# Rescheduling of the DRAM weight-sum accumulations on the GpSimd queue and of the loads that depend on them

A Trainium2 kernel in raw Bass, reviewed for correctness before it was run.

## The reference

~~~python
import jax, jax.numpy as jnp
from jax import lax
import numpy as np
D_MODEL = 1024
BATCH = 1
SEQ = 512
DEPTH = 1
MIX_WIDTH = D_MODEL
N_BRANCH = 3
CONV_A_K = 3
CONF_K = 31
CHUNK = 128
SGU_HEADS = 8
SGU_HEAD_DIM = MIX_WIDTH // SGU_HEADS
D_FF = 4 * D_MODEL
EPS = 1e-6
IN_COLS = 3 * MIX_WIDTH + 2 * MIX_WIDTH + 2 * MIX_WIDTH + N_BRANCH * D_MODEL
SPLITS = tuple(int(s) for s in np.cumsum([MIX_WIDTH] * 7 + [D_MODEL] * 2))
kernel_name = "hybrid_conv_sgu_gated_block"
def rms_norm(x, g):
    xf = x.astype(jnp.float32)
    y = xf * lax.rsqrt(jnp.mean(xf * xf, axis=-1, keepdims=True) + EPS)
    return (y * g.astype(jnp.float32)).astype(x.dtype)
def layer_norm(x, g, b):
    xf = x.astype(jnp.float32)
    mu = jnp.mean(xf, axis=-1, keepdims=True)
    var = jnp.mean(jnp.square(xf - mu), axis=-1, keepdims=True)
    y = (xf - mu) * lax.rsqrt(var + EPS)
    return (y * g.astype(jnp.float32) + b.astype(jnp.float32)).astype(x.dtype)
def causal_dwconv(x, w):
    k, c = w.shape
    return lax.conv_general_dilated(
        x, w[:, None, :].astype(x.dtype), window_strides=(1,), padding=[(k - 1, 0)],
        dimension_numbers=("NWC", "WIO", "NWC"), feature_group_count=c)
def spatial_gating(u, v, ln_g, ln_b, ws, bs):
    b, s, w = v.shape
    v = layer_norm(v, ln_g, ln_b).reshape(b, s // CHUNK, CHUNK, SGU_HEADS, SGU_HEAD_DIM)
    causal = jnp.tril(jnp.ones((CHUNK, CHUNK), dtype=bool))
    ws_c = jnp.where(causal[None], ws, jnp.zeros_like(ws))
    mixed = jnp.einsum("hts,bcshd->bcthd", ws_c, v) + jnp.transpose(bs)[:, :, None]
    return u * mixed.reshape(b, s, w)
def hybrid_mixer(xn, w_in, conv_a_w, conf_dw_w, conf_dw_b, conf_ln_g, conf_ln_b,
                 sgu_ln_g, sgu_ln_b, sgu_ws, sgu_b, w_branch, w_out):
    z = xn @ w_in
    a_h, a_b, a_c, c_a, c_g, s_u, s_v, g_a, g_c, g_s = jnp.split(z, SPLITS, axis=-1)
    y_a = a_b * causal_dwconv(a_c * a_h, conv_a_w)
    y_c = causal_dwconv(c_a * jax.nn.sigmoid(c_g), conf_dw_w) + conf_dw_b
    y_c = jax.nn.silu(layer_norm(y_c, conf_ln_g, conf_ln_b))
    y_s = spatial_gating(jax.nn.gelu(s_u), jax.nn.gelu(s_v), sgu_ln_g, sgu_ln_b, sgu_ws, sgu_b)
    merged = (jax.nn.sigmoid(g_a) * (y_a @ w_branch[0])
              + jax.nn.sigmoid(g_c) * (y_c @ w_branch[1])
              + jax.nn.sigmoid(g_s) * (y_s @ w_branch[2]))
    return merged @ w_out
def setup_inputs(seed: int = 0) -> dict:
    key = jax.random.key(seed)
    ks = jax.random.split(key, 24)
    n = jax.random.normal
    f32 = jnp.float32
    def gain(k, shape):
        return 1.0 + 0.05 * n(k, shape, f32)
    return {
        "x": n(ks[0], (BATCH, SEQ, D_MODEL), f32),
        "norm_mix_pre": gain(ks[1], (DEPTH, D_MODEL)),
        "norm_mix_post": gain(ks[2], (DEPTH, D_MODEL)),
        "norm_ffn_pre": gain(ks[3], (DEPTH, D_MODEL)),
        "norm_ffn_post": gain(ks[4], (DEPTH, D_MODEL)),
        "w_in": n(ks[5], (DEPTH, D_MODEL, IN_COLS), f32) * D_MODEL ** -0.5,
        "conv_a_w": n(ks[6], (DEPTH, CONV_A_K, MIX_WIDTH), f32) * CONV_A_K ** -0.5,
        "conf_dw_w": n(ks[7], (DEPTH, CONF_K, MIX_WIDTH), f32) * CONF_K ** -0.5,
        "conf_dw_b": 0.02 * n(ks[8], (DEPTH, MIX_WIDTH), f32),
        "conf_ln_g": gain(ks[9], (DEPTH, MIX_WIDTH)),
        "conf_ln_b": 0.02 * n(ks[10], (DEPTH, MIX_WIDTH), f32),
        "sgu_ln_g": gain(ks[11], (DEPTH, MIX_WIDTH)),
        "sgu_ln_b": 0.02 * n(ks[12], (DEPTH, MIX_WIDTH), f32),
        "sgu_ws": n(ks[13], (DEPTH, SGU_HEADS, CHUNK, CHUNK), f32) * CHUNK ** -0.5,
        "sgu_b": 1.0 + 0.1 * n(ks[14], (DEPTH, SGU_HEADS, CHUNK), f32),
        "w_branch": n(ks[15], (DEPTH, N_BRANCH, MIX_WIDTH, D_MODEL), f32) * MIX_WIDTH ** -0.5,
        "w_out": n(ks[16], (DEPTH, D_MODEL, D_MODEL), f32) * D_MODEL ** -0.5,
        "w_ff1": n(ks[17], (DEPTH, D_MODEL, D_FF), f32) * D_MODEL ** -0.5,
        "w_ff2": n(ks[18], (DEPTH, D_FF, D_MODEL), f32) * D_FF ** -0.5,
    }
def reference(x, norm_mix_pre, norm_mix_post, norm_ffn_pre, norm_ffn_post, w_in, conv_a_w,
              conf_dw_w, conf_dw_b, conf_ln_g, conf_ln_b, sgu_ln_g, sgu_ln_b, sgu_ws, sgu_b,
              w_branch, w_out, w_ff1, w_ff2):
    for l in range(DEPTH):
        h = rms_norm(x, norm_mix_pre[l])
        m = hybrid_mixer(h, w_in[l], conv_a_w[l], conf_dw_w[l], conf_dw_b[l], conf_ln_g[l],
                         conf_ln_b[l], sgu_ln_g[l], sgu_ln_b[l], sgu_ws[l], sgu_b[l],
                         w_branch[l], w_out[l])
        x = x + rms_norm(m, norm_mix_post[l])
        h = rms_norm(x, norm_ffn_pre[l])
        f = jnp.square(jax.nn.relu(h @ w_ff1[l])) @ w_ff2[l]
        x = x + rms_norm(f, norm_ffn_post[l])
    return x
_drawn_inputs = setup_inputs
def setup_inputs(seed=0):
    import zlib
    import numpy as np
    out = dict(_drawn_inputs(seed))
    spreads = {}
    factors = {'conf_dw_b': 4.471,
     'conf_ln_g': 2.931,
     'conf_ln_b': 8.0,
     'sgu_ln_g': 4.687,
     'sgu_ln_b': 8.0}
    for name, (base, spread) in spreads.items():
        noise = np.random.default_rng([zlib.crc32(name.encode()), seed]).standard_normal(out[name].shape)
        drawn = base * np.exp(spread * noise) if base else spread * noise
        out[name] = __import__('jax').numpy.asarray(drawn.astype(out[name].dtype))
    for name, factor in factors.items():
        out[name] = (out[name] * factor).astype(out[name].dtype)
    return out
~~~

## The kernel before

This version passed the check below.

Parts that the change does not touch are left out, as marked.

~~~python
from contextlib import ExitStack
import concourse.bass as bass
from concourse import mybir
F32 = mybir.dt.float32
F32R = mybir.dt.float32r
ALU = mybir.AluOpType
ACT = mybir.ActivationFunctionType
P = 128
D = 1024
SEQ = 512
KT = D // P
CH = SEQ // P
HALF = D // 2
CONV_A = 3
CONF_K = 31
PAD = CONF_K - 1
QUARTERS = 4
EPS = 1e-6
ROOT_D = 32
assert ROOT_D ** 2 == D
RING = 4
RAW = 2
WARM = 10
X_LOADS = ((0,), (1,), (2, 3), (4, 5), (6, 7))
SUMSQ_BEFORE = {0: (0, 1), 1: (2, 3)}
NORMED_BEHIND = {3: (0, 1, 2, 3), 4: (4, 5, 6, 7)}
COL_A = 0
COL_CONF = COL_A + CONV_A
COL_CONF_B = COL_CONF + CONF_K
COL_LN_G = COL_CONF_B + 1
COL_LN_B = COL_LN_G + 1
COL_SGU_G = COL_LN_B + 1
COL_SGU_B = COL_SGU_G + 1
COLS = COL_SGU_B + 1
ROW_MIX_POST, ROW_FFN_PRE, ROW_FFN_POST = range(3)
U_V = 0
U_MIX = U_V + 2 * CH
PER_TILE = 6
U_GATE = U_MIX + PER_TILE * KT
U_OUT = U_GATE + 3 * 2 * KT
U_FF = U_OUT + KT
HALF_T = SEQ // 2
UP, DOWN = 0, 1
ORDER = ((1, 2, 5, 3, 6, 7, 4), (5, 1, 2, 3, 6, 7, 4))
PER_BLOCK = 2 * len(ORDER[UP])
PER_QUARTER = 2 * PER_BLOCK
UNITS = U_FF + QUARTERS * PER_QUARTER
BLOCK_UNITS = KT
SET_OF = {1: "11", 2: "12", 4: "22", 5: "22-21", 3: "21+12-11-22", 6: "21-22-11", 7: "11-21"}
X_DONE = {"11": 4, "12": 4, "22": 7, "22-21": 8, "21+12-11-22": 9, "21-22-11": 10, "11-21": 11}
H_ORDER = ("22", "22-21", "11", "12", "21+12-11-22", "21-22-11", "11-21")
H_SLOT = {"22": 4, "22-21": 0, "11-21": 0, "11": 1, "21-22-11": 1, "12": 2, "21+12-11-22": 3}
PLAIN = {1: (0, 0), 2: (1, 0), 3: (1, 1)}
SUMS = (5, 7, 6, 4)
FIRST_BLOCK = {5: (0, 0), 7: (1, 1), 6: (1, 1), 4: (1, 0)}
SECOND_BLOCK = {5: (0, 1), 7: (0, 1)}
SUM_ON_TOP = {6: 5, 4: 6}
MATRICES = 2 * QUARTERS
SLOTS = 10
SUM_BYTES = 8192
def ff_unit(q, f, product, h):
    return U_FF + q * PER_QUARTER + f * PER_BLOCK + 2 * ORDER[f].index(product) + h
def piece_of(u):
    q, n = divmod(u - U_FF, PER_QUARTER)
    f, n = divmod(n, PER_BLOCK)
    return q, f, ORDER[f][n // 2], n % 2
def ff_slot(u):
    return (u - U_FF) % SLOTS
def ff_loads(u):
    many = (u - U_FF) // SLOTS + 1
    return 16 * (U_FF // RAW + many if ff_slot(u) < RAW else many)
def block_at(f, block):
    k_half, n_half = block
# ... lines 74 to 80 left out
ON_TOP_OF = {6: 1, 7: 6, 4: 7, 3: 5}
ADDS = {1: (1, 0, 1), 2: (1, 0, 1), 5: (0, 1, -1), 3: (1, 1, -1), 6: (1, 1, -1), 7: (0, 1, -1), 4: (0, 0, 1)}
FIRST_SUMS = tuple((0, product) for product in (5, 1, 3, 4))
def is_read(q, product):
    return product != 2 or q == QUARTERS - 1
def sums_after(q, product, t):
    earlier = sum(2 * is_read(p, n) for p in range(q) for n in ORDER[DOWN])
# ... lines 88 to 91 left out
SOURCE = {"22": "22", "11": "11", "12": "12", "22-21": "22", "11-21": "21", "21-22-11": "11",
          "21+12-11-22": "12"}
FINAL = (2, 3, 0, 1)
SQUARES = ((2, 0), (3, 0), (2, 1), (3, 1), (0, 1), (1, 1), (0, 0), (1, 0))
LAST_PRODUCT = {(1, 0): 2, (1, 1): 6, (0, 1): 7, (0, 0): 4}
TAPS_OWN = (4, 4, 3, 4)
TAPS_NEXT = (3, 3)
N_OWN, N_NEXT = sum(TAPS_OWN), sum(TAPS_NEXT)
N_LATE = CONF_K - 1 - N_OWN - N_NEXT
BLOCKS = ((0, 0), (1, 0), (2, 0), (0, 1), (1, 1), (2, 1), (3, 0), (3, 1))
BLOCK_PIECES = ([(n, piece) for n in range(2) for piece in range(CH - 1)] +
# ... lines 103 to 121 left out
def build(nc, x_d, xt_d, gain_d, units_d, cols_d, rows_d, ws_d, bs_d, out_d):
    kept_d = nc.dram_tensor("mixed_kept", (SEQ, D), F32, kind="Internal").ap()
    sums_d = nc.dram_tensor("weight_sums", (MATRICES * BLOCK_UNITS, P, D), F32, kind="Internal").ap()
    with ExitStack() as ctx:
        place = {}
        def sb(name, shape, dt=F32):
            place[name] = -(-nc.sbuf_base // 32) * 32
            return ctx.enter_context(nc.sbuf_tensor(name, shape, dt))
        def over(name, shape, first, skip=0, dt=F32):
            return nc.alloc_sbuf_tensor_at(name, shape, dt, offset=place[first] + 4 * skip)
        def sem(name):
            return ctx.enter_context(nc.semaphore(name))
# ... lines 134 to 178 left out
        ps = ctx.enter_context(nc.psum_tensor("ps", [P, 8, 512], F32))
# ... lines 180 to 211 left out
        side_summed = [sem(f"side_summed{f}") for f in range(2)]
        three_summed = [sem(f"three_summed{f}") for f in range(2)]
        four_summed = [sem(f"four_summed{f}") for f in range(2)]
        x_loaded = [sem(f"x_loaded{n}") for n in range(CH)]
        x_again = sem("x_again")
# ... lines 217 to 231 left out
        w_lo_ready = sem("w_lo_ready")
        unit_done = sem("unit_done")
        consts_ready = sem("consts_ready")
        cols_scaled = sem("cols_scaled")
# ... lines 236 to 267 left out
        merged_hi = sem("merged_hi")
        merged_lo = sem("merged_lo")
        chan_sum = sem("chan_sum")
        stat_done = sem("stat_done")
        centred = sem("centred")
        squared = sem("squared")
        sq_sum = sem("sq_sum")
        var_step = sem("var_step")
        conf_rstd = sem("conf_rstd")
        scaled = sem("scaled")
        affine = sem("affine")
        silu_th = sem("silu_th")
        silu = sem("silu")
        y_c_hi = sem("y_c_hi")
        y_c_lo = sem("y_c_lo")
        block_done = sem("block_done")
        mixed_in = sem("mixed_in")
        x_copied = sem("x_copied")
        x_hi_ready = sem("x_hi_ready")
        x_lo_ready = sem("x_lo_ready")
        x_diff = sem("x_diff")
        mixed_kept = [sem(f"mixed_kept{n}") for n in range(CH)]
        back_loaded = sem("back_loaded")
        end_row_loaded = sem("end_row_loaded")
        kept = sem("kept")
        joined = sem("joined")
        rectified = sem("rectified")
        hidden = sem("hidden")
        hidden_diff = sem("hidden_diff")
        set_hi_ready = sem("set_hi_ready")
        set_lo_ready = sem("set_lo_ready")
        tile_done = sem("tile_done")
        mlp_sum = sem("mlp_sum")
        out_weighted = sem("out_weighted")
        end_root = sem("end_root")
        end_rstd = sem("end_rstd")
        out_ready = sem("out_ready")
        out_stored = sem("out_stored")
        def block_whole(engine, c, half, before, first_unit):
            if c < CH - 1:
                engine.wait_ge(block_done, before + BLOCKS.index((c, half)) + 1)
            else:
                engine.wait_ge(unit_done, first_unit + CH * (half + 1))
        block = ctx.enter_context(nc.Block())
        @block.sync
        def _(sp):
            def load(unit, slot):
                sp.dma_start(raw[:, slot, :], units_d[unit]).then_inc(raw_loaded[slot], 16)
            def x_load(c):
                sp.dma_start(resid[:, c, :], x_d[c * P:(c + 1) * P, :]).then_inc(x_loaded[c], 16)
            def xt_load(n):
                ks = X_LOADS[n]
                sp.dma_start(xt[:, ks[0]:ks[-1] + 1, :], xt_d[ks[0]:ks[-1] + 1].rearrange("k p t -> p k t")
                             ).then_inc(xt_loaded[n], 16)
            sp.dma_start(raw[:, 0, 0:HALF], units_d[0, :, 0:HALF]).then_inc(half_loaded, 16)
            sp.dma_start(raw[:, 0, HALF:], units_d[0, :, HALF:]).then_inc(raw_loaded[0], 16)
            xt_load(2)
            load(1, 1)
            xt_load(3)
            for u in range(RAW, 3 * RAW):
                sp.wait_ge(w_lo_ready, u - RAW + 1)
                load(u, u % RAW)
                if u == RAW:
                    xt_load(4)
                elif u < 2 * RAW + 1:
                    for c in range(CH // 2):
                        x_load(CH // 2 * (u - RAW - 1) + c)
            sp.dma_start(cols[:, :, :], cols_d).then_inc(cols_loaded, 16)
            with sp.Fori(3, U_FF // RAW) as i:
                for slot in range(RAW):
                    sp.wait_ge(w_lo_ready, i * RAW + (slot - RAW + 1))
                    load(i * RAW + slot, slot)
            def ff_load(u):
                q, f, product, h = piece_of(u)
                slot = ff_slot(u)
                if u - U_FF >= SLOTS:
                    sp.wait_ge(w_lo_ready, u - SLOTS + 1)
                elif slot < 2:
                    sp.wait_ge(w_lo_ready, u - RAW + 1)
                elif slot < 4:
                    sp.wait_ge(spatial_done, KT)
                    sp.wait_ge(a_step, 3 * KT)
                    sp.wait_ge(s_step, 3 * KT)
                elif slot < 6:
                    sp.wait_ge(y_c_lo, KT)
                elif slot < 8:
                    sp.wait_ge(mixed_in, 4 * CH)
                else:
                    sp.wait_ge(mixed_kept[CH - 2 + h], 16)
                    sp.wait_ge(sumsq_ready, 4 * CH)
                if product in PLAIN:
                    src = units_d[U_FF + (2 * q + f) * BLOCK_UNITS + block_at(f, PLAIN[product]) + h]
                else:
                    src = sums_d[(2 * q + f) * BLOCK_UNITS + sum_at(product) + h]
                sp.dma_start(slots[slot], src).then_inc(raw_loaded[slot], 16)
            for n in range(4):
                ff_load(U_FF + n)
            for f in range(2):
                sp.wait_ge(two_summed[f], 16 * QUARTERS)
                sp.wait_ge(side_summed[f], 16 * QUARTERS)
                sp.wait_ge(three_summed[f], 16 * QUARTERS)
                sp.wait_ge(four_summed[f], 16 * QUARTERS)
            for n in range(4, 6):
                ff_load(U_FF + n)
            for c in range(CH):
                if c == CH - 1:
                    for n in range(6, 8):
                        ff_load(U_FF + n)
                sp.wait_ge(mixed_in, 4 * c + 4)
                sp.dma_start(kept_d[c * P:(c + 1) * P, :], resid[:, c, :]).then_inc(mixed_kept[c], 16)
            for u in range(U_FF + 8, UNITS):
                ff_load(u)
            sp.wait_ge(unit_done, ff_unit(QUARTERS - 1, UP, 4, 1) + 1)
            for c in range(CH):
                sp.wait_ge(mixed_kept[c], 16)
            sp.dma_start(end_row, rows_d[ROW_FFN_POST:ROW_FFN_POST + 1, :].to_broadcast([P, D])
                         ).then_inc(end_row_loaded, 16)
            sp.dma_start(back[:, :, :], kept_d.rearrange("(c p) n -> p c n", p=P)).then_inc(back_loaded, 16)
            for n, c in enumerate(FINAL):
                for half in range(2):
                    sp.wait_ge(out_ready, 2 * n + half + 1)
                    w = slice(half * HALF, (half + 1) * HALF)
                    sp.dma_start(out_d[c * P:(c + 1) * P, w], by_token[:, c, w]).then_inc(out_stored, 16)
            sp.wait_ge(out_stored, 16 * 2 * CH)
        @block.gpsimd
        def _(pool):
            nc.gpsimd.memset(power[:, :], -0.5).then_inc(consts_ready, 1)
            nc.gpsimd.memset(ident[:, :], 0.0).then_inc(consts_ready, 1)
            nc.gpsimd.memset(mean_of[:, :], 1.0 / D).then_inc(consts_ready, 1)
            nc.gpsimd.memset(ones[:, :].bitcast(F32), 1.0).then_inc(consts_ready, 1)
            pool.wait_ge(consts_ready, 4)
            nc.gpsimd.affine_select(out=ident[:, :], in_=ident[:, :], compare_op=ALU.not_equal,
                                    fill=1.0, base=0, pattern=[[-1, P]],
                                    channel_multiplier=1).then_inc(consts_ready, 1)
            steps = 0
            def inverse_rms(n, column, second=None):
                nonlocal steps
                pool.wait_ge(sumsq_ready, max(column, second or 0) + 1)
                other = 0.0 if second is None else sumsq[:, second:second + 1]
                nc.gpsimd.tensor_scalar(meansq[:, n:n + 1], sumsq[:, column:column + 1], other, EPS,
                                        ALU.add, ALU.add).then_inc(meansq_step, 1)
                steps += 1
                pool.wait_ge(meansq_step, steps)
                nc.gpsimd.tensor_tensor(rstd[:, n:n + 1], meansq[:, n:n + 1], power[:, 0:1],
                                        ALU.pow).then_inc(rstd_ready, 1)
            for c in range(CH):
                inverse_rms(c, c)
            def load_spatial(j, slot):
                pool.dma_start(ws_raw[:, slot, :], ws_d[j]).then_inc(spatial_loaded[slot], 16)
                pool.dma_start(bs_row[:, slot, :],
                               bs_d[j:j + 1, :].to_broadcast([P, P])).then_inc(spatial_loaded[slot], 16)
            def mask_spatial(slot, loads):
                pool.wait_ge(spatial_loaded[slot], loads)
                nc.gpsimd.affine_select(out=ws_raw[:, slot, :], in_=ws_raw[:, slot, :],
                                        compare_op=ALU.is_ge, fill=0.0, base=0, pattern=[[1, P]],
                                        channel_multiplier=-1).then_inc(ws_masked, 1)
            for j in range(2):
                load_spatial(j, j)
            pool.wait_ge(bn_ready, 3 * CH)
            nc.gpsimd.tensor_scalar(v_rstd[:, 0, :], mv[:, :, 1], 1.0, EPS, ALU.mult,
                                    ALU.add).then_inc(v_rstd_ready, 1)
            pool.wait_ge(v_rstd_ready, 1)
            nc.gpsimd.tensor_tensor(v_rstd[:, 1, :], v_rstd[:, 0, :], power[:, :],
                                    ALU.pow).then_inc(v_rstd_ready, 1)
            def sum_of(m, product):
                at = m * BLOCK_UNITS + sum_at(product)
                return sums_d[at:at + 2].rearrange("h p n -> (h p) n")
            def two_blocks(m, product, summed):
                q, f = divmod(m, 2)
                copies = len(SUMS) * (q + 1 if product == 5 else QUARTERS)
                pool.wait_ge(first_copied[f], 16 * copies)
                at = U_FF + m * BLOCK_UNITS + block_at(f, SECOND_BLOCK[product])
                pool.dma_start(sum_of(m, product), units_d[at:at + 2].rearrange("h p n -> (h p) n"),
                               accum_op=ALU.add, max_dma_last_dim=SUM_BYTES).then_inc(summed[f], 16)
            def three_blocks(m):
                f = m % 2
                pool.wait_ge(two_summed[f], 16 * QUARTERS)
                pool.dma_start(sum_of(m, 6), sum_of(m, 5), accum_op=ALU.add,
                               max_dma_last_dim=SUM_BYTES).then_inc(three_summed[f], 16)
            def four_blocks(m):
                f = m % 2
                pool.wait_ge(three_summed[f], 16 * QUARTERS)
                pool.dma_start(sum_of(m, 4), sum_of(m, 6), accum_op=ALU.add,
                               max_dma_last_dim=SUM_BYTES).then_inc(four_summed[f], 16)
            for j in range(KT):
                if j >= 2:
                    pool.wait_ge(s_step, 3 * (j - 1))
                    load_spatial(j, j % 2)
                mask_spatial(j % 2, 32 * (j // 2 + 1))
                if j:
                    two_blocks(j - 1, 5, two_summed)
            two_blocks(MATRICES - 1, 5, two_summed)
            for j in range(KT):
                two_blocks(j, 7, side_summed)
                three_blocks(j)
                pool.wait_ge(conf_tap, KT * (N_OWN + N_NEXT) + N_LATE * (j + 1))
                if j == 0:
                    pool.wait_ge(s_step, 3 * KT)
                    nc.gpsimd.tensor_copy(u_act[:, :], conf[:, j, :]).then_inc(chan_sum, 1)
                else:
                    pool.wait_ge(chan_sum, j)
                    nc.gpsimd.tensor_tensor(u_act[:, :], u_act[:, :], conf[:, j, :],
                                            ALU.add).then_inc(chan_sum, 1)
            for j in range(1, KT):
                pool.wait_ge(squared, j + 1)
                if j > 1:
                    pool.wait_ge(sq_sum, j - 1)
                nc.gpsimd.tensor_tensor(nrm[:, 0, :], nrm[:, 0, :], nrm[:, j, :],
                                        ALU.add).then_inc(sq_sum, 1)
            for m in range(MATRICES):
                four_blocks(m)
            for c in range(CH):
                inverse_rms(CH + 2 * c, CH + 3 * c, CH + 3 * c + 1)
                inverse_rms(CH + 2 * c + 1, CH + 3 * c + 2)
            for n, c in enumerate(FINAL):
                first = min(SQUARES.index((c, half)) for half in range(2))
                pool.wait_ge(sumsq_ready, 4 * CH + first + 1)
                nc.gpsimd.tensor_scalar(meansq[:, 3 * CH + n:3 * CH + n + 1],
                                        sumsq[:, 4 * CH + first:4 * CH + first + 1], EPS, 0.0,
                                        ALU.add, ALU.add).then_inc(meansq_step, 1)
        @block.scalar
        def _(act):
            def copy_hi(dst, src, scale=1.0):
                return nc.scalar.activation(dst, src, ACT.Copy, scale=scale)
            def split_hi(u, into=None, free=True):
                act.wait_ge(raw_loaded[u.raw], u.loads())
                if free and u.first >= RING:
                    act.wait_ge(unit_done, u.times(1, 1 - RING))
                copy_hi(w_hi[:, u.ring, :] if into is None else into,
                        raw[:, u.raw, :]).then_inc(w_hi_ready, 1)
            def ff_hi(u, into=None, free=True):
                slot = ff_slot(u)
                act.wait_ge(raw_loaded[slot], ff_loads(u))
                if free:
                    act.wait_ge(unit_done, u + 1 - RING)
                copy_hi(w_hi[:, u % RING, :] if into is None else into, slots[slot]).then_inc(w_hi_ready, 1)
            def after(u):
                act.wait_ge(unit_done, u.times(1, 1))
            def sum_squares(n, src, dump):
                nc.scalar.activation(dump, src, ACT.Square, scale=1 / ROOT_D,
                                     accum_out=sumsq[:, n:n + 1]).then_inc(sumsq_ready, 1)
            act.dma_start(xt[:, 0, :], xt_d[0]).then_inc(xt_loaded[0], 16)
            act.dma_start(gain[:, :], gain_d).then_inc(gain_loaded, 16)
            act.dma_start(xt[:, 1, :], xt_d[1]).then_inc(xt_loaded[1], 16)
            act.wait_ge(consts_ready, 1)
            nc.scalar.activation(sumsq[:, 0:CH], power[:, :], ACT.Copy).then_inc(table_ready, 1)
            def gain_hi(n):
                act.wait_ge(xt_loaded[n], 16)
                for k in X_LOADS[n]:
                    nc.scalar.activation(c_hi[:, k, :], xt[:, k, :], ACT.Copy,
                                         scale=gain[:, k:k + 1]).then_inc(gained_hi, 1)
            act.wait_ge(half_loaded, 16)
            copy_hi(w_hi[:, 0, 0:HALF], raw[:, 0, 0:HALF]).then_inc(half_hi, 1)
            act.wait_ge(gain_loaded, 16)
            gain_hi(0)
            act.wait_ge(raw_loaded[0], 16)
            copy_hi(w_hi[:, 0, HALF:], raw[:, 0, HALF:]).then_inc(w_hi_ready, 1)
            gain_hi(1)
            for n in range(1, CH):
                gain_hi(n + 1)
                split_hi(Count(n))
            def xn_hi(ks):
                for k in ks:
                    act.wait_ge(xn_ready, k + 1)
                    copy_hi(a_hi[:, k, :], xt[:, k, :]).then_inc(act_hi_ready, 1)
            for n in range(2 * CH):
                u = Count(U_V + n)
                after(u)
                for c in SUMSQ_BEFORE.get(n, ()):
                    act.wait_ge(x_loaded[c], 16)
                    if c == 0:
                        act.wait_ge(table_ready, 1)
                    if c >= 2:
                        act.wait_ge(sumsq_ready, c - 1)
                    sum_squares(c, resid[:, c, :].rearrange("p (b n) -> p b n", b=2),
                                ps[:, CH + 2 * (c % 2):CH + 2 * (c % 2) + 2, :])
                if n == CH - 2:
                    act.wait_ge(rstd_spread, 1)
                    nc.scalar.activation(row_rstd[:, :], ps[:, 2 * CH - 1, :], ACT.Copy).then_inc(row_rstd_ready, 1)
                split_hi(u.plus(RING))
                xn_hi(NORMED_BEHIND.get(n, ()))
                if n % CH == CH - 1:
                    half = n // CH
                    for c in range(CH):
                        act.wait_ge(rstd_ready, c + 1)
                        nc.scalar.activation(by_token[:, c, half * HALF:(half + 1) * HALF],
                                             ps[:, half * CH + c, :], ACT.Gelu_apprx_tanh,
                                             scale=rstd[:, c:c + 1]).then_inc(v_ready, 1)
            def copy_first(j, f, product):
                source = j.times(BLOCK_UNITS, U_FF + block_at(f, FIRST_BLOCK[product]))
                into = j.times(BLOCK_UNITS, sum_at(product))
                act.dma_start(sums_d[bass.ds(into, 2)].rearrange("h p n -> (h p) n"),
                              units_d[bass.ds(source, 2)].rearrange("h p n -> (h p) n")
                              ).then_inc(first_copied[f], 16)
            def mix_tile(u, j, b):
                tile = j.times(1)
                if j.first >= 2:
                    act.wait_ge(first_copied[b], Count(j.first // 2, j.i, 1).times(16 * len(SUMS)))
                copy_first(j, b, 5)
                after(u)
                if j.first:
                    act.wait_ge(glu_ready, j.times(1))
                nc.scalar.activation(th, ps[:, 0, :], ACT.Tanh, scale=0.5).then_inc(th_ready, 1)
                split_hi(u.plus(RING))
                copy_first(j, b, 7)
                after(u.plus(1))
                split_hi(u.plus(1 + RING))
                act.wait_ge(cols_scaled, 1)
                act.wait_ge(glu_ready, j.times(1, 1))
                nc.scalar.activation(conf[:, tile, :], glu[:, tile, 0:SEQ], ACT.Identity,
                                     bias=cols[:, tile, COL_CONF_B:COL_CONF_B + 1],
                                     scale=cols[:, tile, COL_CONF:COL_CONF + 1]
                                     ).then_inc(tap0_ready, 1)
                if j.first:
                    act.wait_ge(spatial_done, j.times(1))
# ... lines 583 to 626 left out
            for b in range(2):
                gate(Count(U_GATE + 2 * b), Count(b), b)
                behind_branch(Count(U_GATE + 2 * b))
            with act.Fori(0, KT // 2 - 1) as i:
                for b in range(2):
                    u = Count(U_GATE + 4 + 2 * b, i, 4)
                    gate(u, Count(2 + b, i, 2), b)
                    behind_branch(u)
            for j in range(KT):
                u = Count(U_GATE + 2 * KT + 2 * j)
                gate(u, Count(KT + j), j % 2)
                if j in (2, 3):
# ... lines 639 to 660 left out
            with act.Fori(0, KT // 2) as i:
                for b in range(2):
                    u = Count(U_GATE + 4 * KT + 2 * b, i, 4)
                    j = Count(b, i, 2)
                    gate(u, Count(2 * KT + b, i, 2), b)
# ... lines 666 to 671 left out
            def first_ff(units):
                for n in units:
                    act.wait_ge(unit_done, U_OUT + n + 1)
                    ff_hi(U_FF + n, free=False)
            def part(c):
                return slice(c % 2 * P, (c % 2 + 1) * P)
            def x_turned(c):
# ... lines 679 to 691 left out
                if c >= 2:
                    if c == 2:
                        act.wait_ge(block_done, len(BLOCKS) - 2)
                    if c == 3:
                        act.wait_ge(unit_done, U_FF)
                    act.wait_ge(x_diff, c - 1)
                    copy_hi(xs_hi["22-21"][:, :, part(c)], x_of["22-21"][:, :, part(c)]).then_inc(x_hi_ready, 1)
# ... lines 699 to 717 left out
            def done(q, f, product, h):
                act.wait_ge(unit_done, ff_unit(q, f, product, h) + 1)
            def split_behind(q, f, product, h):
                u = ff_unit(q, f, product, h) + RING
# ... lines 722 to 737 left out
            def set_hi(q, name):
                copy_hi(hs_hi[name], h_of[SOURCE[name]][:, :, :]).then_inc(set_hi_ready, 1)
            for q in range(QUARTERS):
                done(q, UP, 1, 0)
                if q:
# ... lines 743 to 806 left out
                for product in ORDER[DOWN]:
# ... lines 808 to 817 left out
                    for n, (c, half) in enumerate(SQUARES):
                        if q < QUARTERS - 1 or LAST_PRODUCT[c // 2, half] != product:
                            continue
                        act.wait_ge(mlp_sum, sums_after(q, product, c % 2))
# ... lines 822 to 832 left out
        def _(dve):
# ... lines 834 to 846 left out
            def after(u):
                dve.wait_ge(unit_done, u.times(1, 1))
            def gain_lo(n):
                for k in X_LOADS[n]:
# ... lines 851 to 1001 left out
            with dve.Fori(0, KT // 2) as i:
                for b in range(2):
                    u = Count(U_GATE + 2 * b, i, 4)
                    j = Count(b, i, 2)
                    after(u)
# ... lines 1007 to 1015 left out
            for j in range(KT):
                u = Count(U_GATE + 2 * KT + 2 * j)
                after(u)
                split_lo(u.plus(RING))
# ... lines 1020 to 1043 left out
            with dve.Fori(0, KT // 2) as i:
                for b in range(2):
                    u = Count(U_GATE + 4 * KT + 2 * b, i, 4)
                    j = Count(b, i, 2)
                    after(u)
# ... lines 1049 to 1077 left out
            for c in range(CH):
# ... lines 1079 to 1096 left out
                if c == CH - 1:
                    ff_lo(U_FF + 2)
                dve.wait_ge(rstd_ready, CH + 2 * c + 2)
                dve.wait_ge(mixed_in, 4 * c + 4)
# ... lines 1101 to 1103 left out
                for n in {CH - 2: (0, 1), CH - 1: (3,)}.get(c, ()):
                    ff_lo(U_FF + n)
            def minus(dst, first, second):
                return nc.vector.scalar_tensor_tensor(out=dst[:, :, :], in0=first[:, :, :], scalar=-1.0,
                                                      in1=second[:, :, :], op0=ALU.mult, op1=ALU.subtract)
            def done(q, f, product, h):
                dve.wait_ge(unit_done, ff_unit(q, f, product, h) + 1)
            def split_behind(q, f, product, h):
                u = ff_unit(q, f, product, h) + RING
# ... lines 1113 to 1144 left out
            def finish(n, halves=(0, 1)):
# ... lines 1146 to 1151 left out
                for half in halves:
                    nc.vector.scalar_tensor_tensor(out=by_token[:, c, half_of(half)],
# ... lines 1154 to 1156 left out
                                                   op1=ALU.add).then_inc(out_ready, 1)
            for q in range(QUARTERS):
                done(q, UP, 1, 0)
                split_behind(q, UP, 1, 0)
# ... lines 1161 to 1242 left out
                for n, product in enumerate(ORDER[DOWN]):
# ... lines 1244 to 1247 left out
                    if last_set:
                        set_lo(q, last_set)
                    if q == QUARTERS - 1 and product == 6:
                        for c in (2, 3):
                            weigh(c, 0)
                    if q == QUARTERS - 1 and product == 7:
                        dve.wait_ge(out_weighted, 4)
                        finish(0)
                    if q == QUARTERS - 1 and product == 4:
                        dve.wait_ge(mlp_sum, sums_after(q, product, 0))
                        weigh(0, 0)
# ... lines 1259 to 1264 left out
                    for h in range(2):
                        if q == QUARTERS - 1 and product == 6:
                            dve.wait_ge(mlp_sum, sums_after(q, product, 1))
                            weigh(2 + h, 1)
                        split_behind(q, DOWN, product, h)
                    if product == 5:
                        for t in range(2):
                            add_product(q, product, t)
                    if q < QUARTERS - 1:
                        continue
                    if product == 2:
# ... lines 1276 to 1287 left out
        def _(pe):
# ... lines 1289 to 1297 left out
            def channel_unit(u, hi, low, bank, before_tile=None):
                ready(u)
                for k in range(KT):
# ... lines 1301 to 1303 left out
                    mm = products(bank, w_hi[:, u.ring, w], w_lo[:, u.ring, w], hi[:, k, :], low[:, k, :],
                                  k == 0, k == KT - 1)
                mm.then_inc(unit_done, 1)
            def token_block(c, piece, hi, low, right_hi, right_lo, bank):
                for n in range(2):
# ... lines 1309 to 1313 left out
            def token_unit(u, piece, half, hi, low, before_block={}):
                ready(u)
                for c in range(CH):
                    if c in before_block:
                        before_block[c]()
                    mm = token_block(c, piece, hi, low, w_hi[:, u.ring, :], w_lo[:, u.ring, :],
                                     half * CH + c)
                mm.then_inc(unit_done, 1)
            def turn(n, c, banks):
                pe.wait_ge(normed, n + 1)
# ... lines 1324 to 1329 left out
            def resident_products(first_unit, hi, low, second_hi, second_lo, before_piece, between):
                for n, piece in BLOCK_PIECES:
# ... lines 1332 to 1340 left out
                    if c == CH - 1:
                        mm.then_inc(unit_done, 1)
                    elif piece == CH - 1:
                        mm.then_inc(block_done, 1)
# ... lines 1345 to 1357 left out
            for k in range(2):
# ... lines 1359 to 1370 left out
                mm = unit_0(c_lo, w_hi, k)
            mm.then_inc(unit_done, 1)
            def spread():
                pe.wait_ge(consts_ready, 5)
# ... lines 1375 to 1403 left out
            with pe.Fori(0, KT // 2) as i:
                for b in range(2):
                    pair(Count(U_GATE + 2 * b, i, 4), b_hi, b_lo, b, y_a_lo)
            for j in range(KT):
                pair(Count(U_GATE + 2 * KT + 2 * j), c_hi, c_lo, j % 2, y_s_lo)
                if j == 1:
                    pe.wait_ge(chan_sum, KT)
                    nc.tensor.matmul(ps[:, 4, :], mean_of[:, :], u_act[:, :], start=True,
                                     stop=True).then_inc(stat_done, 1)
                if j == 4:
                    pe.wait_ge(sq_sum, KT - 1)
                    nc.tensor.matmul(ps[:, 5, :], mean_of[:, :], nrm[:, 0, :], start=True,
                                     stop=True).then_inc(stat_done, 1)
            first_gate = Count(U_GATE + 4 * KT)
            channel_unit(first_gate, a_hi, a_lo, 0)
            channel_unit(first_gate.plus(1), b_hi, b_lo, 1, lambda k: pe.wait_ge(y_c_lo, k + 1))
            pair(first_gate.plus(2), b_hi, b_lo, 1)
            with pe.Fori(0, KT // 2 - 1) as i:
                for b in range(2):
                    pair(Count(U_GATE + 4 * KT + 4 + 2 * b, i, 4), b_hi, b_lo, b)
            def turn_between(n, piece):
                for c in range(CH - 1):
# ... lines 1426 to 1431 left out
            def up_unit(q, product, h, between=None):
# ... lines 1433 to 1435 left out
                for e in range(2):
# ... lines 1437 to 1446 left out
                    if e == 0 and between:
                        between()
                mm.then_inc(unit_done, 1)
            def down_tile(q, product, t):
                hi, low = hs_hi[SET_OF[product]], hs_lo[SET_OF[product]]
# ... lines 1452 to 1471 left out
            def down_bank_free(q, product, t):
# ... lines 1473 to 1476 left out
                elif on(product):
                    pe.wait_ge(mlp_sum, sums_after(q, ON_TOP_OF[product], t))
            for q in range(QUARTERS):
                for product in ORDER[UP]:
                    for h in range(2):
# ... lines 1482 to 1486 left out
                for product in ORDER[DOWN]:
# ... lines 1488 to 1492 left out
                    down_bank_free(q, product, 1)
                    down_tile(q, product, 1).then_inc(unit_done, 2)
SILU_TILES = {5: (0,), 6: (1, 2, 3), 7: (4, 5, 6, 7)}
def resident(buffer, n):
    return buffer[:, 2 * n:2 * n + 2, :].rearrange("p k t -> p (k t)")
def kernel(x, norm_mix_pre, norm_mix_post, norm_ffn_pre, norm_ffn_post, w_in, conv_a_w, conf_dw_w,
# ... lines 1499 to 1512 left out
    units = [token_units(s_v), interleave(c_g, c_a, a_h, a_c, a_b, s_u), interleave(g_a, w_branch[0]),
             interleave(g_s, w_branch[2]), interleave(g_c, w_branch[1]), token_units(w_out)]
    for q in range(QUARTERS):
        up = w_ff1[:, q * D:(q + 1) * D].reshape(2, CH, P, 2, 2, 2, P)
        units += [up.transpose(0, 3, 4, 2, 5, 1, 6).reshape(-1, P, D), token_units(w_ff2[q * D:(q + 1) * D])]
# ... lines 1518 to 1532 left out
    ins = [nc.dram_tensor(name, a.shape, F32, kind="ExternalInput").ap() for name, a in arrays.items()]
    out = nc.dram_tensor("y_out", (SEQ, D), F32, kind="ExternalOutput").ap()
# ... lines 1535 to 1538 left out
~~~

## The change

The seven-product MLP scheme needs three- and four-block weight sums, which accumulating DRAM-to-DRAM DMAs on the GpSimd queue build in `sums_d`. All sixteen used to be issued and waited for before the first summed unit was loaded. The change issues only those of matrices 0 to 3 (quarters 0 and 1) before the MLP, spread out behind the gate pairs. Those of matrices 4 to 7 go behind MLP units, and SP waits for them only when it reaches quarter 2.

~~~diff
--- before.py
+++ after.py
@@ -364,10 +364,10 @@
                 ff_load(U_FF + n)
             for f in range(2):
                 sp.wait_ge(two_summed[f], 16 * QUARTERS)
                 sp.wait_ge(side_summed[f], 16 * QUARTERS)
-                sp.wait_ge(three_summed[f], 16 * QUARTERS)
-                sp.wait_ge(four_summed[f], 16 * QUARTERS)
+                sp.wait_ge(three_summed[f], 16 * (QUARTERS // 2))
+                sp.wait_ge(four_summed[f], 16 * (QUARTERS // 2))
             for n in range(4, 6):
                 ff_load(U_FF + n)
             for c in range(CH):
                 if c == CH - 1:
@@ -375,8 +375,12 @@
                         ff_load(U_FF + n)
                 sp.wait_ge(mixed_in, 4 * c + 4)
                 sp.dma_start(kept_d[c * P:(c + 1) * P, :], resid[:, c, :]).then_inc(mixed_kept[c], 16)
             for u in range(U_FF + 8, UNITS):
+                if u == U_FF + 2 * PER_QUARTER:
+                    for f in range(2):
+                        sp.wait_ge(three_summed[f], 16 * QUARTERS)
+                        sp.wait_ge(four_summed[f], 16 * QUARTERS)
                 ff_load(u)
             sp.wait_ge(unit_done, ff_unit(QUARTERS - 1, UP, 4, 1) + 1)
             for c in range(CH):
                 sp.wait_ge(mixed_kept[c], 16)
@@ -445,9 +449,9 @@
                 pool.dma_start(sum_of(m, 6), sum_of(m, 5), accum_op=ALU.add,
                                max_dma_last_dim=SUM_BYTES).then_inc(three_summed[f], 16)
             def four_blocks(m):
                 f = m % 2
-                pool.wait_ge(three_summed[f], 16 * QUARTERS)
+                pool.wait_ge(three_summed[f], 16 * (QUARTERS if m >= KT // 2 else QUARTERS // 2))
                 pool.dma_start(sum_of(m, 4), sum_of(m, 6), accum_op=ALU.add,
                                max_dma_last_dim=SUM_BYTES).then_inc(four_summed[f], 16)
             for j in range(KT):
                 if j >= 2:
@@ -458,28 +462,42 @@
                     two_blocks(j - 1, 5, two_summed)
             two_blocks(MATRICES - 1, 5, two_summed)
             for j in range(KT):
                 two_blocks(j, 7, side_summed)
-                three_blocks(j)
                 pool.wait_ge(conf_tap, KT * (N_OWN + N_NEXT) + N_LATE * (j + 1))
                 if j == 0:
                     pool.wait_ge(s_step, 3 * KT)
                     nc.gpsimd.tensor_copy(u_act[:, :], conf[:, j, :]).then_inc(chan_sum, 1)
                 else:
                     pool.wait_ge(chan_sum, j)
                     nc.gpsimd.tensor_tensor(u_act[:, :], u_act[:, :], conf[:, j, :],
                                             ALU.add).then_inc(chan_sum, 1)
+            def behind_pair(n):
+                pool.wait_ge(unit_done, U_GATE + 2 * n)
+            three_blocks(0)
             for j in range(1, KT):
+                if j == KT // 2:
+                    three_blocks(1)
                 pool.wait_ge(squared, j + 1)
                 if j > 1:
                     pool.wait_ge(sq_sum, j - 1)
                 nc.gpsimd.tensor_tensor(nrm[:, 0, :], nrm[:, 0, :], nrm[:, j, :],
                                         ALU.add).then_inc(sq_sum, 1)
-            for m in range(MATRICES):
+            for m in range(2, KT // 2):
+                behind_pair(KT + 2 * m)
+                three_blocks(m)
+            for m in range(KT // 2):
+                behind_pair(2 * KT + 2 * m)
                 four_blocks(m)
             for c in range(CH):
                 inverse_rms(CH + 2 * c, CH + 3 * c, CH + 3 * c + 1)
                 inverse_rms(CH + 2 * c + 1, CH + 3 * c + 2)
+            for m in range(KT // 2, MATRICES):
+                pool.wait_ge(unit_done, U_FF + 6 * (m - KT // 2) + RING)
+                three_blocks(m)
+            for m in range(KT // 2, MATRICES):
+                pool.wait_ge(unit_done, U_FF + 5 * m + RING)
+                four_blocks(m)
             for n, c in enumerate(FINAL):
                 first = min(SQUARES.index((c, half)) for half in range(2))
                 pool.wait_ge(sumsq_ready, 4 * CH + first + 1)
                 nc.gpsimd.tensor_scalar(meansq[:, 3 * CH + n:3 * CH + n + 1],
~~~

## The check

The check is the build for the chip, then a run in the instruction-level simulator with its race detector on. The run must end, and the outputs must be finite and agree with the reference within bounds. The ways it can end:

A. it passes
B. a data race: two accesses to the same memory (SBUF, PSUM or DRAM) that nothing orders, a PSUM bank conflict among them
C. a semaphore race: a wait that different increments can meet, or an increment or clear that is not ordered with a wait and can change what the wait sees
D. deadlock or hang: instructions wait on each other for ever, whether the build finds the cycle, the simulator stops, or the run times out
E. NaN or inf turns up in an output or on the way
F. wrong values: finite, but they differ from the reference by more than the check allows
G. a read of memory that was never written or still holds another tile's data, or an access out of bounds
H. the build refuses the kernel: no space, an operand or instruction that the hardware rules do not allow, or a check of the builder such as low-precision accumulation
I. the chip stops the program with an error

## The review, before the run

Constants: `KT` 8, `QUARTERS` 4, `MATRICES` 8, `PER_BLOCK` 14, `PER_QUARTER` 28, `U_GATE` 56, `U_OUT` 104, `U_FF` 112, `UNITS` 224. Matrix m is 2q+f, so matrices 0–3 are quarters 0–1. Each `three_summed[f]` and `four_summed[f]` still gets four increments of 16.

**Which sums SP may read.** Before `ff_load(U_FF + 4)`, SP waits for all of `two_summed` and `side_summed`, and for 32 on `three_summed[f]` and `four_summed[f]`. `piece_of` gives q < 2 for every u < `U_FF + 56`, so only matrices 0–3 are read until then. At `u == U_FF + 2 * PER_QUARTER`, which lies inside `range(U_FF + 8, UNITS)`, SP waits for 64 on both. No summed unit is loaded ahead of its wait. While SP reads matrices 0–3, Pool writes matrices 4–7, which are other blocks of `sums_d`.

**Partial count on `three_summed`.** A wait at 32 is sound only if m = 4..7 cannot contribute to it. Pool issues 0, 1, 2, 3, and then `four_blocks(0)` and `four_blocks(1)` wait for 32 on the two semaphores. Only later in program order does Pool issue `three_blocks(4)`. So 32 means exactly {0, 2} or {1, 3}. The 64 for m ≥ 4 is the full total.

**Partial count on `four_summed`.** This place deserves the least trust, because Pool never waits on `four_summed` itself. The second group starts with `four_blocks(4)`, behind `unit_done >= U_FF + 24`. PE cannot finish unit `U_FF + 4` until SP loads it, and SP loads it only after `four_summed` reaches 32 for both f. The chain SP wait, load, `raw_loaded`, split, PE, `unit_done`, Pool wait orders the first group before the second. The increments cannot mix.

**Accumulate order.** `three_blocks(m)` reads sum 5 behind `two_summed[f] >= 64`. It writes block 6 after Pool has passed the full `first_copied` wait in every `two_blocks(j, 7)`. `four_blocks(m)` reads sum 6 behind the three-sum wait. Block 4 was copied under the same `first_copied` total. The additions are the same ones in the same order, so the numerics do not change.

**Deadlock before the MLP.** The `chan_sum` loop now runs without `three_blocks` inside it, and PE still gets `chan_sum` 8. `three_blocks(0)` and `three_blocks(1)` wait only for DMAs already issued. The `sq_sum` loop is complete before the first `behind_pair`, so PE's `sq_sum` wait at j = 4 does not depend on Pool reaching unit 80. The `behind_pair` values are `U_GATE` + 24, 28, then 32, 36, 40, 44. All are gate units that need nothing later from Pool. The `inverse_rms` calls for `mixed_in` and the second norm follow `four_blocks(3)` and stay ahead of every wait on an MLP unit.

**Deadlock inside the MLP.** `three_blocks(4..7)` wait for `U_FF` + 4, 10, 16, 22. Units 0–3 are plain and are loaded before SP's sum waits. `four_blocks(4..7)` wait for `U_FF` + 24, 29, 34, 39. SP can load through `U_FF + 55` without the late sums, so PE reaches 39 and SP's wait at 56 is met. Down products add 2 to `unit_done` and reach every threshold by `wait_ge`. The `FINAL` loop comes after all this and is needed only in quarter 3.

**Orderings lost by the move.** The removed `two_summed` waits guarded no SBUF buffer. `u_act` is still guarded by `s_step` and `chan_sum`, `conf` by `conf_tap`, and `nrm` by `squared` and `sq_sum`. PSUM is untouched.

**Build.** `behind_pair` uses names in scope, and the DMA shapes and operands are unchanged. All late DMAs are waited for before SP finishes.

Chances: A 90%, B 3%, C 3%, D 2%, E 0.3%, F 0.7%, G 0.5%, H 0.3%, I 0.2%.

Forecast: A

## The result

The version passed the check. It also gave the right result on a Trainium2 chip.

## An earlier try

An earlier version of this change deadlocked:

~~~text
DeadlockException: Deadlock detected!
simulate(): machine quiescent with 42 timeline(s) still parked — deadlock:
  core 0 I-1801: parked on SemWait { wait: SyncWait { sync_type: semaphore, id: 106, ant_name: Some("raw_loaded6"), wait_mode: sem_ge_imm, wait_value: Some(96), wait_reg: None }, receive_overhead_ns: 4 }
  core 0 I-258: parked on SemWait { wait: SyncWait { sync_type: semaphore, id: 119, ant_name: Some("four_summed1"), wait_mode: sem_ge_imm, wait_value: Some(64), wait_reg: None }, receive_overhead_ns: 0 }
  core 0 I-4294: parked on SemWait { wait: SyncWait { sync_type: semaphore, id: 144, ant_name: Some("w_hi_ready"), wait_mode: sem_ge_imm, wait_value: Some(169), wait_reg: None }, receive_overhead_ns: 7 }
  core 0 I-4296: parked on DeviceAcquire { device: Engine { engine: DVE, component: WAIT_STAGE }, role: OTHER, parts: DeviceParts { mask: 65535, mode: 0 } }
  core 0 I-4298: parked on DeviceAcquire { device: Engine { engine: DVE, component: WAIT_STAGE }, role: OTHER, parts: DeviceParts { mask: 65535, mode: 0 } }
[cut]
~~~

From that version to this one:

~~~diff
--- before.py
+++ after.py
@@ -486,22 +486,22 @@
                 behind_pair(KT + 2 * m)
                 three_blocks(m)
             for m in range(KT // 2):
                 behind_pair(2 * KT + 2 * m)
                 four_blocks(m)
             for c in range(CH):
                 inverse_rms(CH + 2 * c, CH + 3 * c, CH + 3 * c + 1)
                 inverse_rms(CH + 2 * c + 1, CH + 3 * c + 2)
             for m in range(KT // 2, MATRICES):
-                pool.wait_ge(unit_done, U_FF + BLOCK_UNITS * (m - KT // 2) + RING)
+                pool.wait_ge(unit_done, U_FF + 6 * (m - KT // 2) + RING)
                 three_blocks(m)
             for m in range(KT // 2, MATRICES):
-                pool.wait_ge(unit_done, U_FF + BLOCK_UNITS * m + RING)
+                pool.wait_ge(unit_done, U_FF + 5 * m + RING)
                 four_blocks(m)
             for n, c in enumerate(FINAL):
                 first = min(SQUARES.index((c, half)) for half in range(2))
                 pool.wait_ge(sumsq_ready, 4 * CH + first + 1)
                 nc.gpsimd.tensor_scalar(meansq[:, 3 * CH + n:3 * CH + n + 1],
                                         sumsq[:, 4 * CH + first:4 * CH + first + 1], EPS, 0.0,
                                         ALU.add, ALU.add).then_inc(meansq_step, 1)
         @block.scalar
         def _(act):
~~~

## Which parts matter

Each of these was run through the same check:

- the change without its part at lines 368 to 369 (from `sp.wait_ge(three_summed[f], 16 * QUARTERS)`) of the kernel before: deadlocked ("DeadlockException: Deadlock detected! / simulate(): machine quiescent with 14 timeline(s) still parked — deadlock: /   core 0 I-138: parked on SemWait { wait: SyncWait { sync_type: semaphore, id: 116, ant_name: Some("three_summed0"), wait_mode: sem_ge_imm, wait_value: Some(64), wait_reg: None }, receive_overhead_ns: 0 }")
- the change without its part at lines 379 to 379 (from `ff_load(u)`) of the kernel before: failed with a data race ("RaceCondition: Single-core race (core 0) / READ(weight_sums) without proper synchronization with prior op WRITE(weight_sums) that updates three_summed0 to 48, but this READ only waited on three_summed0 >= 32. Both are SDMA packets (numbered per (queue, engine) ring, over the whole run, in the order their producers registered them): prior is packets on SWDGE queue 0 (qPoolDynamic) engines 0,1,2,3,4,5,6,7,8,9,10,11,12,13,14,15 (#40 on engine 0); current is packets on HWDGE queue of SP (qSPDynamicHW) engines 0,1,2,3,4,5,6,7,8,9,10,11,12,13,14,15 (#189 on en")
- the change without its part at lines 449 to 449 (from `pool.wait_ge(three_summed[f], 16 * QUARTERS)`) of the kernel before: deadlocked ("DeadlockException: Deadlock detected! / simulate(): machine quiescent with 53 timeline(s) still parked — deadlock: /   core 0 I-138: parked on SemWait { wait: SyncWait { sync_type: semaphore, id: 118, ant_name: Some("four_summed0"), wait_mode: sem_ge_imm, wait_value: Some(32), wait_reg: None }, receive_overhead_ns: 0 }")

## Why

The change holds because each wait for a partial count can be met only by the increments it means. Each late sum is also issued behind a unit that PE can finish without that sum.

**SP's wait at quarter 2.** In SP's stream, `if u == U_FF + 2 * PER_QUARTER:` puts waits for `16 * QUARTERS` = 64 in front of `ff_load(U_FF + 56)`. SP can load units `U_FF` to `U_FF + 55` without them, so `unit_done` can reach `U_FF + 56` = 168 and no more. In Pool's stream, `four_blocks(7)` stands behind `pool.wait_ge(unit_done, U_FF + 5 * m + RING)`, which is `U_FF + 39`. That is below the ceiling, so the fourth increment of `four_summed[1]` arrives.

**The earlier try.** Its only shown difference is the factor `BLOCK_UNITS` = 8 in the two thresholds. `four_blocks(4..7)` then waited for `U_FF` + 36, 44, 52 and 60. The last is 172, above the ceiling of 168.

In SP's order, the wait for `four_summed1` at 64 comes before the load of unit `U_FF + 56`. In Pool's order, the wait for 172 comes before the DMA that would give that count. SP waited for Pool, Pool for PE, and PE for a unit that SP had not loaded.

The report fits these numbers. `raw_loaded6` at 96 is the sixth load of slot 6, and 56 % 10 = 6 with 56 // 10 + 1 = 6. `w_hi_ready` at 169 is the split of unit 168. SP waits for `four_summed0` at 64 before `four_summed1`, so it had passed that wait; matrix 6 needed only `U_FF + 52`. The thresholds of `three_blocks` also fell, but their old values (up to `U_FF + 28`) lay under the ceiling.

**SP's first wait.** Before `ff_load(U_FF + 4)` SP asks for `16 * (QUARTERS // 2)` = 32. With the old 64 the run deadlocked on `three_summed0`. SP's wait stands before the load of unit `U_FF + 4`, so `unit_done` cannot pass `U_FF + 4`. Pool needs `U_FF + 10` before `three_blocks(5)`, and `three_blocks(6)`, which gives the fourth increment, comes after that.

**The wait at quarter 2 left out.** The detector reported a read of `weight_sums` that had waited only for `three_summed0 >= 32`, against a write that takes it to 48. Matrices 0, 2 and 4 give 16, 32 and 48, so the write is `three_blocks(4)`. Pacing by `unit_done` sets when these DMAs may start, not when they have landed; SP's wait for 64 is what orders the reads.

**The wait inside `four_blocks`.** With 64 for every m, Pool stops at `four_blocks(0)`. The remaining `three_blocks(4)` and `three_blocks(6)` stand later in Pool's own stream. That run deadlocked with SP on `four_summed0` at 32.

**Why 32 is unambiguous.** Pool issues `three_blocks(0..3)`, then passes both waits for 32, and only later issues `three_blocks(4)`. For `four_summed`, `four_blocks(4)` waits for `U_FF + 24`. PE cannot reach that until SP has passed its waits for 32 and loaded unit `U_FF + 4`.

**Not settled.** Issuing `three_blocks(4)` ahead of the first `four_blocks` waits was not run. Leaving out the `behind_pair` waits, or moving `three_blocks` back into the `chan_sum` loop, was not run. Thresholds between the passing and failing factors were not run. Nothing shown gives the time gained.

## On a chip

The chip run gave the right result, but one correct run does not prove the ordering at every timing of the DMAs. The Trainium skill's "DMA: Bandwidth & Descriptors" says that the engines of one DMA finish independently, that a shared semaphore's count can be filled by a later DMA, and that an accumulating DMA can lose another write landing in between. In the code, the new partial counts are protected because no later DMA on the same semaphore is issued until the lower count has been reached.

## The review in hindsight

The forecast was right. The step that decided it was "SP can load through `U_FF + 55` without the late sums, so PE reaches 39 and SP's wait at 56 is met." It sets the highest unit PE can finish against the highest threshold Pool waits for. The same comparison, with 60 in place of 39, exposes the earlier try's deadlock.

The review also singled out the partial count on `four_summed`, where Pool itself never waits. It traced the chain from SP's wait through the load and PE back to `unit_done`. The line "SP waits for 64 on both" before quarter 2 named the ordering whose removal produced the reported race. Its account of Pool's order on `three_summed` agrees with the run in which the lower wait in `four_blocks` was taken out. The evidence shows no real flaw in it.

## What to carry to other kernels

When work is postponed behind a consumer's progress counter, find the highest value that counter can reach before the postponed result is needed, and check that every threshold is at or below it. Here `U_FF + 39` passed and `U_FF + 60` deadlocked against a ceiling of `U_FF + 56`. When a wait for a full count is split into a partial and a full one, check that no DMA with a later increment can be issued before the partial count has been reached, and that no wait asks for increments which its own queue issues afterwards. Keep a completion wait in front of the read: starting the writer early by pacing does not order the two.
